# A change to a kernel

A Trainium2 kernel in raw Bass. Each change is traced through the code before it is run; then its result is given, and at the end why.

## The inputs

From the reference program:

~~~python
D_MODEL = 1024
BATCH = 1
SEQ = 2048
DEPTH = 1
D_MIX = D_MODEL
ATTN_WIDTH = D_MIX // 2
SSM_WIDTH = D_MIX - ATTN_WIDTH
QK_NOPE_DIM = 128
QK_ROPE_DIM = 64
V_HEAD_DIM = 128
N_ATTN_HEADS = ATTN_WIDTH // V_HEAD_DIM
Q_RANK = D_MODEL // 4
KV_RANK = D_MODEL // 8
ROPE_THETA = 10000.0
Q_BLOCK = 128
SSM_GROUP_CH = 16
SSM_GROUPS = SSM_WIDTH // SSM_GROUP_CH
SSM_STATE = 64
DT_MIN = 1e-3
DT_MAX = 1e-1
EPS = 1e-6
SPLITS = (Q_RANK, KV_RANK, QK_ROPE_DIM, ATTN_WIDTH, SSM_WIDTH, SSM_WIDTH)
D_IN = sum(SPLITS)
CTX_LEN = 256
GRID_W = 64
HEAD_DIM = 64
ATTN_HEADS = 8
ATTN_KV_HEADS = 2
GQA_GROUP = ATTN_HEADS // ATTN_KV_HEADS
RET_HEADS = 4
RET_QK_DIM = 64
RET_V_DIM = 128
ATTN_WIDTH_2 = ATTN_HEADS * HEAD_DIM
RET_WIDTH = RET_HEADS * RET_V_DIM
MIX_WIDTH = ATTN_WIDTH_2 + RET_WIDTH
PROJ_SIZES = (ATTN_WIDTH_2, ATTN_KV_HEADS * HEAD_DIM, ATTN_KV_HEADS * HEAD_DIM,
              RET_HEADS * RET_QK_DIM, RET_HEADS * RET_QK_DIM, RET_WIDTH, RET_WIDTH)
N_GROUPS = 4
def setup_inputs(seed=0):
    out = dict(first_inputs(seed))
    for name, value in second_inputs(seed + 1).items():
        if name != "x":
            out[name + "_2"] = value
    return out
def setup_inputs(seed=0):
    import zlib
    import numpy as np
    out = dict(_drawn_inputs(seed))
    spreads = {}
    factors = {'s5_lam_re': 64.0,
     'b_glu': 8.0,
     'ctx_2': 4.735,
     'c_ctx_2': 4.066,
     'b_ada_2': 6.044,
     'norm1_g_2': 5.173,
     'attn_q_norm_2': 8.0,
     'attn_k_norm_2': 8.0,
     'ret_gn_g_2': 8.0,
     'ret_gn_b_2': 8.0,
     'norm2_g_2': 4.031,
     'moe_b_grp_2': 8.0,
     'moe_b_exp_2': 27.973}
    for name, (base, spread) in spreads.items():
        noise = np.random.default_rng([zlib.crc32(name.encode()), seed]).standard_normal(out[name].shape)
        drawn = base * np.exp(spread * noise) if base else spread * noise
        out[name] = jnp.asarray(drawn.astype(out[name].dtype))
    for name, factor in factors.items():
        out[name] = (out[name] * factor).astype(out[name].dtype)
    return out
~~~

## The kernel

This version passes the check below. Parts that the changes do not touch are left out, as marked.

~~~python
import math
from contextlib import ExitStack
import numpy as np
import concourse.bass as bass
from concourse import mybir
F32 = mybir.dt.float32
I32 = mybir.dt.int32
F32R = mybir.dt.float32r
ALU = mybir.AluOpType
ACT = mybir.ActivationFunctionType
AX_X = mybir.AxisListType.X
ds = bass.ds
P = 128
# ... lines 14 to 17 left out
NT = SEQ // P
EPS = 1e-6
QR, KVR, RD = 256, 128, 64
# ... lines 21 to 27 left out
NCH = SEQ // T8
NG, GC, NS = 32, 16, 64
# ... lines 30 to 34 left out
def bcast(ap, shape):
    return ap.to_broadcast(shape)
# ... lines 37 to 76 left out
        for sem in self.cleared:
            self.nc.release_semaphore(sem)
        self.spent.extend(self.sems)
    def sb(self, name, shape, dt=F32):
        return self.ctx.enter_context(self.nc.sbuf_tensor(f"{self.stage}_{name}", shape, dt))
    def ps(self, name, shape=(P, BANK), dt=F32):
        return self.ctx.enter_context(self.nc.psum_tensor(f"{self.stage}_{name}", list(shape), dt))
    def sem(self, name):
        self.sems.append(self.nc.alloc_semaphore(f"{self.stage}_{name}"))
        return self.sems[-1]
def in_turn(eng, sem):
    n = [0]
    def do(ins):
        n[0] += 1
        ins.then_inc(sem, 1)
        eng.wait_ge(sem, n[0])
# ... lines 93 to 103 left out
GB = 8
DG = 2 * GB
HG = GB // 2
NDG = 2 * NG
POWERS = T8 + 1
TABLES = ("Bb", "Cf", "Bf", "Cb")
def project_1(nc, I, D, C):
    with ExitStack() as ctx:
# ... lines 112 to 150 left out
        S = {n: k.sem(n) for n in names}
        x_loaded, stored_1, stored_2 = ([k.sem(f"{n}{b}") for b in range(2)] for n in ("x_loaded", "stored_1_", "stored_2_"))
        w_cols = [(0, ZC)] + [(ZC + n * AW, ZC + (n + 1) * AW) for n in range(3)]
        w_loaded = [k.sem(f"w_loaded{n}") for n in range(4)]
# ... lines 155 to 411 left out
        def _(dve):
# ... lines 413 to 415 left out
            def rotate(i, src, dst, heads):
                shape = [P, heads, half]
# ... lines 418 to 433 left out
            def rope_angles():
                shape = [P, NT, RD // 2]
# ... lines 436 to 442 left out
            def power_angles():
                shape = [P, NDG, POWERS]
# ... lines 445 to 476 left out
            def bases():
                shape = [P, NDG, GC]
# ... lines 479 to 493 left out
            def table(c):
                q, what = c // 4, TABLES[c % 4]
                shape = [P, GB, POWERS, GC]
# ... lines 497 to 514 left out
            def angles(m):
                shape = [P, HG, NCH]
# ... lines 517 to 607 left out
def attention(nc, I, C, M, stage, copied, heads, dv, key_tiles, scale, nope, key_sets, sets_of_head, value_parts, parts_of_head, load_query,
              query_dmas, values, out):
    with ExitStack() as ctx:
# ... lines 611 to 643 left out
        S = {n: k.sem(n) for n in names}
# ... lines 645 to 647 left out
        stored = [k.sem(f"stored{b}") for b in range(2)]
# ... lines 649 to 706 left out
        def _(pool):
# ... lines 708 to 725 left out
            def modulation(t):
# ... lines 727 to 732 left out
                shape = [P, 2, KC, P]
# ... lines 734 to 954 left out
def s5(nc, I, D, C, M):
    TURNS = NG // HG
    HD2 = 2 * HG
    with ExitStack() as ctx:
# ... lines 959 to 974 left out
        S = {n: k.sem(n) for n in names}
# ... lines 976 to 1167 left out
        def _(dve):
# ... lines 1169 to 1189 left out
            shape = [GC, NG, GC]
# ... lines 1191 to 1198 left out
def mix_1(nc, I, D, C, M):
    with ExitStack() as ctx:
# ... lines 1201 to 1225 left out
        S = {n: k.sem(n) for n in names}
        loaded, x_loaded, stored, y_loaded = ([k.sem(f"{n}{b}") for b in range(2)] for n in ("loaded", "x_loaded", "stored", "y_loaded"))
# ... lines 1228 to 1329 left out
                dve.scalar_tensor_tensor(flat(tha), flat(tha), 1.0, GA[b][:], ALU.add, ALU.mult).then_inc(S["step"], 1)
# ... lines 1331 to 1340 left out
                dve.tensor_tensor(a[:], a[:], thg[:], ALU.mult).then_inc(S["step"], 1)
# ... lines 1342 to 1381 left out
        def _(act):
# ... lines 1383 to 1390 left out
            def tile(t):
# ... lines 1392 to 1408 left out
                act.activation(sd_a[:], ss_a[:], ACT.Sqrt, bias=eps4[:], scale=4 / AW).then_inc(S["std_ready"], 1)
# ... lines 1410 to 1419 left out
                act.activation(CH[b][:, 0:SM, :].rearrange("p a b -> p (a b)"), pTr[:], ACT.Copy).then_inc(S["ca_ready"], 1)
                act.wait_ge(S["cs_ready"], i + 1)
                act.activation(CH[b][:, SM:KC, :], CS[:], ACT.Copy).then_inc(S["cs_high"], 1)
# ... lines 1423 to 1426 left out
            def weights_high(chunks):
                for c in chunks:
                    act.activation(WH[:, c, :], low_part(c).bitcast(F32), ACT.Copy, scale=out_g[:, c:c + 1]).then_inc(S["w_high"], 1)
# ... lines 1430 to 1488 left out
HR, RV = 4, 128
CTX = 256
NC2 = CTX // P
RW = HR * RV
QA, KA, RQ = HA * HD, HKV * HD, HR * HD
PROJ = QA + 2 * KA + 2 * RQ + 2 * RW
BANKS2 = ((0, 512), (512, 1024), (1024, 1280), (1280, 1792), (1792, 2304))
EARLY = 1
def project_2(nc, I, D, C, M):
    with ExitStack() as ctx:
# ... lines 1499 to 1506 left out
        Z = k.sb("Z", [P, NH + 2 * HR, HD])
        ZR = k.sb("ZR", [P, NH + 2 * HR, HD])
        t1, t2 = k.sb("t1", [P, NH + 2 * HR, HD // 2]), k.sb("t2", [P, NH + 2 * HR, HD // 2])
# ... lines 1510 to 1520 left out
        names = """weights_loaded turn ssq_done std_ready rstd_ready h_ready hT_ps hT_ready z_ps zq_moved zk_moved zr_moved v_moved g_moved
            hss_done hsd_ready hr_ready zn_ready roped tr_ps tr_moved sq_ready rope_1 kr_moved w_high w_split hT_full hT_low v_stored t_stored""".split()
        S = {n: k.sem(n) for n in names}
        x_loaded = [M["x_first_loaded"], k.sem("x_loaded1")]
        w_loaded = M["w_in_2_loaded"] + [k.sem(f"w_loaded{n}") for n in range(EARLY, len(BANKS2))]
# ... lines 1526 to 1547 left out
        def _(sp):
# ... lines 1549 to 1558 left out
            for n in range(EARLY, len(BANKS2)):
                lo, hi = BANKS2[n]
                sp.dma_start(low_part(n).bitcast(F32), w_view[:, :, lo:hi]).then_inc(w_loaded[n], 16)
            def store(t):
# ... lines 1563 to 1567 left out
                sp.dma_start(D["vr"].rearrange("(h p) x -> p h x", p=P)[:, :, ds(t.i * RV, RV)], VR[:].rearrange("p (h d) -> p h d", d=RV)).then_inc(S["v_stored"], 16)
                sp.dma_start(D["gr"].rearrange("(h p) x -> p h x", p=P)[:, :, ds(t.i * RV, RV)], GR[:].rearrange("p (h d) -> p h d", d=RV)).then_inc(S["v_stored"], 16)
# ... lines 1570 to 1636 left out
        def _(act):
            def square_sum(t):
# ... lines 1639 to 1644 left out
                act.activation(std[b][:], ssq[b][:], ACT.Sqrt, bias=C["eps"][:], scale=1 / DM).then_inc(S["std_ready"], 1)
            def modulate(t):
# ... lines 1647 to 1655 left out
                act.activation(HH[b][:], HF[:], ACT.Copy).then_inc(S["hT_ready"], 1)
            def tile(t):
# ... lines 1658 to 1665 left out
                act.activation(VR[:], pZ[3][:], ACT.Copy).then_inc(S["v_moved"], 1)
# ... lines 1667 to 1669 left out
                act.activation(GR[:], pZ[4][:], ACT.Copy).then_inc(S["g_moved"], 1)
# ... lines 1671 to 1673 left out
            def moves(t):
                for n in range(3):
# ... lines 1676 to 1680 left out
                    act.activation(dst.rearrange("p a b -> p (a b)"), (pR, pT[0], pT[1])[n][:, 0:width], ACT.Copy).then_inc(S["tr_moved"], 1)
            act.sem_inc(S["tr_moved"], 1)
            def weights_high(n):
                lo, hi = BANKS2[n]
                act.wait_ge(w_loaded[n], 16)
                act.activation(WH[:, :, lo:hi], low_part(n).bitcast(F32), ACT.Copy).then_inc(S["w_high"], 1)
# ... lines 1687 to 1696 left out
        def _(dve):
            half = HD // 2
            def normalise(t):
                i, b = t.i, t.b
                dve.wait_ge(S["std_ready"], i + 1)
# ... lines 1702 to 1708 left out
            def tile(t):
# ... lines 1710 to 1722 left out
                dve.tensor_copy(Z[:, NH:NH + HR, :].rearrange("p h d -> p (h d)"), pZ[1][:, 2 * KA:BANK]).then_inc(S["zk_moved"], 1)
                dve.wait_ge(S["z_ps"], 5 * i + 3)
                dve.tensor_copy(Z[:, NH + HR:NH + 2 * HR, :].rearrange("p h d -> p (h d)"), pZ[2][:, 0:RQ]).then_inc(S["zr_moved"], 1)
                if not is_last(t):
                    low(after(t))
            def norm_rope(t):
# ... lines 1729 to 1739 left out
                dve.tensor_tensor(Z[:, 0:NH, :], Z[:, 0:NH, :], bcast(hr[:].unsqueeze(2), [P, NH, HD]), ALU.mult).then_inc(S["zn_ready"], 1)
                dve.wait_ge(S["zn_ready"], 2 * i + 1)
                dve.tensor_tensor(Z[:, 0:HA, :], Z[:, 0:HA, :], bcast(gq[:].unsqueeze(1), [P, HA, HD]), ALU.mult)
                dve.tensor_tensor(Z[:, HA:NH, :], Z[:, HA:NH, :], bcast(gk[:].unsqueeze(1), [P, HKV, HD]), ALU.mult).then_inc(S["zn_ready"], 1)
                dve.wait_ge(S["zn_ready"], 2 * i + 2)
                all_h = NH + 2 * HR
# ... lines 1746 to 1749 left out
                else:
                    shape = [P, all_h, half]
                    c = bcast(cos[:, ds(i, 1), :], shape)
                    s = bcast(sin[:, ds(i, 1), :], shape)
# ... lines 1754 to 1762 left out
                dve.tensor_scalar(KR[:], ZR[:, NH + HR:all_h, :].rearrange("p h d -> p (h d)"), 1.0, None, ALU.mult).then_inc(S["kr_moved"], 1)
# ... lines 1764 to 1775 left out
def attention_2(nc, C, D):
# ... lines 1777 to 1786 left out
    scale = HD ** -0.5
    with ExitStack() as ctx:
# ... lines 1789 to 1807 left out
        names = """v_loaded v_ones k_zeros k_rows k_split k_high q_zeros q_high_act q_high q_split max_ps maxed top_ready row_ps row_ready
            v_high v_low p_high p_low s_ps p_ready o_ps rec_ready o_ready zeros_ready yb_zeroed""".split()
        S = {n: k.sem(n) for n in names}
        k_loaded = [k.sem(f"k_loaded{g}") for g in range(HKV)]
        q_loaded = [k.sem(f"q_loaded{b}") for b in range(2)]
        stored = [k.sem(f"stored{b}") for b in range(2)]
        block = ctx.enter_context(nc.Block())
        @block.sync
        def _(sp):
# ... lines 1817 to 1832 left out
            for i in range(NT):
# ... lines 1834 to 1837 left out
                sp.dma_start(D["ao2"].rearrange("(h p) t -> p h t", p=HD)[:, :, i * P:(i + 1) * P], OT[i % 2][:]).then_inc(stored[i % 2], 16)
            for b in range(2):
                sp.wait_ge(stored[b], 16 * (NT // 2))
            sp.wait_ge(S["yb_zeroed"], 16 * (NB - SURE))
        @block.gpsimd
        def _(pool):
# ... lines 1844 to 1846 left out
            for g in range(HKV):
                pool.memset(KL[g][0:HD, :].bitcast(F32), 0.0).then_inc(S["k_zeros"], 1)
            pool.wait_ge(S["k_zeros"], HKV)
# ... lines 1850 to 1862 left out
        def _(pe):
# ... lines 1864 to 1883 left out
            def max_to_row(u):
# ... lines 1885 to 1889 left out
                tr.then_inc(S["row_ps"], 1)
            def scores(t):
# ... lines 1892 to 1902 left out
                pe.matmul(pB[t % 2][:], KL[g][:, tile], QA2[i % 2][:, heads, :], start=False, stop=True).then_inc(S["s_ps"], 1)
            def apply(t):
# ... lines 1905 to 1916 left out
                pe.matmul(pO[u % 2][:], VH[:, j, g, :], low, start=False, stop=last).then_inc(S["o_ps"], 1)
# ... lines 1918 to 1933 left out
        def _(act):
            def row(u):
                c = u * TURNS + NG2
                i, g = divmod(u, HKV)
                act.wait_ge(S["row_ps"], u + 1)
                if u < 2 * HKV:
                    act.wait_ge(S["q_zeros"], 2)
                else:
                    act.wait_ge(S["s_ps"], (u - 2 * HKV + 1) * KT2)
                act.activation(QA2[i % 2][0:1, g * G4:(g + 1) * G4, :].rearrange("p h t -> p (h t)"), pA[c % 2][0:1, 0, :], ACT.Copy).then_inc(S["row_ready"], 1)
            def high_values(g):
                act.activation(VH[:, :, g, :], V1[:, :, g, :], ACT.Copy).then_inc(S["v_high"], 1)
            act.wait_ge(q_loaded[0], 32)
            act.activation(QA2[0][HD:P], RQ[0][HD:P], ACT.Copy).then_inc(S["q_high_act"], 1)
            for g in range(HKV):
                act.wait_ge(k_loaded[g], 32)
                act.activation(KH[g][:], KX[g][:], ACT.Copy).then_inc(S["k_high"], 1)
# ... lines 1951 to 1955 left out
            for t in range(STEPS):
                u, j = divmod(t, KT2)
                act.wait_ge(S["s_ps"], t + 1)
                if t >= RING:
                    act.wait_ge(S["o_ps"], t - RING + 1)
                act.activation(PT[:, t % RING, :], pB[t % 2][:], ACT.Exp, scale=scale).then_inc(S["p_ready"], 1)
                act.wait_ge(S["p_ready"], t + 1)
                act.activation(PH[:, t % RING, :], PT[:, t % RING, :], ACT.Copy).then_inc(S["p_high"], 1)
# ... lines 1964 to 1966 left out
        def _(dve):
# ... lines 1968 to 1970 left out
            def split_queries(i):
                b = i % 2
                dve.wait_ge(q_loaded[b], 32 * (i // 2 + 1))
                if i >= 2:
                    dve.wait_ge(S["s_ps"], (i - 1) * HKV * KT2)
# ... lines 1976 to 1992 left out
            def top_of(u):
                dve.wait_ge(S["maxed"], (u + 1) * NG2)
                if u >= 2:
                    dve.wait_ge(S["row_ps"], u - 1)
                dve.tensor_reduce(top[u % 2][:], part[:], AX_X, ALU.max, negate=True).then_inc(S["top_ready"], 1)
            def finish(u):
                i, g = divmod(u, HKV)
                o = pO[u % 2]
                dve.wait_ge(S["o_ps"], (u + 1) * KT2)
# ... lines 2002 to 2005 left out
                if g == 0 and i >= 2:
                    dve.wait_ge(stored[i % 2], 16 * (i // 2))
# ... lines 2008 to 2024 left out
                if g == 0 and i + 1 < NT:
                    split_queries(i + 1)
            finish(UNITS - 1)
def retention(nc, I, D, C, M):
    with ExitStack() as ctx:
        k = Kit(nc, ctx, "r", C["spent"])
        NTT = NT + NC2
        GRP = NT // 4
        TURNS = 1 + 2 * GRP
        expo = k.sb("expo", [P, 5, P])
        ecol = k.sb("ecol", [P, 5])
        dec, neg, e, l1, lg = (k.sb(n, [P, HR, 3]) for n in ("dec", "neg", "e", "l1", "lg"))
        cols = k.sb("cols", [P, HR, 5])
        DT, DB, XI = (k.sb(n, [P, HR, P]) for n in ("DT", "DB", "XI"))
        gn = k.sb("gn", [P, HR, 2, RV])
        Q, K_ = ([k.sb(f"{n}{b}", [P, SEQ]) for b in range(2)] for n in ("Q", "K"))
        KT = [k.sb(f"KT{b}", [P, NTT, HD]) for b in range(2)]
# ... lines 2042 to 2048 stand in the diff
        W = [k.sb(f"W{b}", [P, KC, BANK]) for b in range(2)]
        alone = k.sb("alone", [P, KC, P])
        b_row, g2, row = (k.sb(n, [P, DM]) for n in ("b_row", "g2", "row"))
# ... lines 2052 to 2062 stand in the diff
            return TURNS * h + r
        def turn_s(h, j):
# ... lines 2065 to 2071 stand in the diff
                b = h % 2
                sp.dma_start(KT[b][:].rearrange("p n d -> p (n d)"), D["krt"][h * P:(h + 1) * P, :]).then_inc(kv_loaded[b], 16)
                sp.dma_start(V[b][:].rearrange("p n d -> p (n d)"), D["vr"][h * P:(h + 1) * P, :]).then_inc(kv_loaded[b], 16)
            def load_qk(h):
                b = h % 2
                for half in range(2):
# ... lines 2078 to 2084 stand in the diff
                sp.dma_start(b_row[:], I["b_rows"][:, h, :]).then_inc(S["loaded_b"], 16)
            def store(h):
                sp.wait_ge(S["out_ready"], h + 1)
                sp.dma_start(D["ret"][h * P:(h + 1) * P, :], O[h % 2][:].rearrange("p n d -> p (n d)")).then_inc(stored[h % 2], 16)
            sp.dma_start(dec[:], I["ret_decay"]).then_inc(S["loaded_d"], 16)
            sp.dma_start(ecol[:], I["ret_ecol"]).then_inc(S["loaded_d"], 16)
            sp.dma_start(expo[:], I["ret_expo"]).then_inc(S["loaded_d"], 16)
            load_kv(0)
            sp.wait_ge(S["k_zeros"], 2)
            load_qk(0)
            load_w(0)
            load_w(1)
            load_gate(0)
            load_bias(0)
            sp.dma_start(gn[:], I["ret_gn"]).then_inc(S["loaded_n"], 16)
            sp.dma_start(g2[:], I["g2_row"]).then_inc(S["loaded_n"], 16)
            load_kv(1)
            load_qk(1)
            for h in range(HR):
                if h + 1 < HR:
                    for n in range(2):
                        sp.wait_ge(S["row_ps"], 2 * h + n + 1)
                        load_w(2 * h + 2 + n)
                if h >= 1:
                    store(h - 1)
                sp.wait_ge(S["row_ready"], h + 1)
                sp.dma_start(D["gates"][:, h * DM:(h + 1) * DM], row[:]).then_inc(S["row_stored"], 16)
                if h + 1 < HR:
                    load_bias(h + 1)
                if h + 2 < HR:
                    sp.wait_ge(S["o_ps"], GRP * (h + 1))
# ... lines 2116 to 2122 stand in the diff
                sp.wait_ge(stored[b], 16 * (HR // 2))
            sp.wait_ge(S["row_stored"], 16 * HR)
        @block.scalar
        def _(act):
            act.wait_ge(S["neg_ready"], 1)
            act.activation(e[:], neg[:], ACT.Exp).then_inc(S["e_ready"], 1)
            act.wait_ge(S["e_ready"], 1)
            act.activation(l1[:], e[:], ACT.Ln, bias=C["one"][:]).then_inc(S["l_ready"], 1)
            act.wait_ge(S["lg_ready"], 1)
            for h in range(HR):
                act.activation(cols[:, h, 0:2], ecol[:, 0:2], ACT.Exp, scale=lg[:, h, 0:1])
                act.activation(cols[:, h, 2:4], ecol[:, 2:4], ACT.Exp, scale=lg[:, h, 1:2])
                a = act.activation(cols[:, h, 4:5], ecol[:, 4:5], ACT.Exp, scale=lg[:, h, 2:3])
            a.then_inc(S["cols_ready"], 1)
            for h in range(HR):
                act.activation(DT[:, h, :], expo[:, 0, :], ACT.Exp, scale=lg[:, h, 0:1])
                act.activation(DB[:, h, :], expo[:, 1, :], ACT.Exp, scale=lg[:, h, 1:2])
                a = act.activation(XI[:, h, :], expo[:, 4, :], ACT.Exp, scale=lg[:, h, 2:3])
            a.then_inc(S["exps_ready"], 1)
            def states_moved(h):
                act.wait_ge(S["u_ps"], (1 + GRP) * h + 1)
                if h:
                    act.wait_ge(S["o_ps"], GRP * h)
                src = pX[turn_u(h, 0) % 2]
                act.activation(SS[0:HD, 0, :], src[0:HD, 0:RV], ACT.Copy)
                act.activation(SS[HD:P, NT - 1, :], src[HD:P, 0:RV], ACT.Copy).then_inc(S["u_moved"], 1)
                for j in range(GRP):
                    act.wait_ge(S["u_ps"], (1 + GRP) * h + j + 2)
                    act.activation(UU[:, 4 * j:4 * j + 4, :].rearrange("p a b -> p (a b)"), pX[turn_u(h, j + 1) % 2][:], ACT.Copy).then_inc(S["u_moved"], 1)
            def normalised(h):
                act.wait_ge(S["stats_ready"], 2 * h + 1)
                act.activation(sd[:], aggr[:, :, 1], ACT.Sqrt, bias=C["eps"][:]).then_inc(S["std_ready"], 1)
                act.wait_ge(S["stats_ready"], 2 * h + 2)
                if h >= 2:
                    act.wait_ge(stored[h % 2], 16 * (h // 2))
                for n in range(NT):
                    a = act.activation(O[h % 2][:, n, :], pO[n // 4][:, n % 4 * RV:(n % 4 + 1) * RV], ACT.Identity,
                                       bias=shift[:, n:n + 1], scale=rs[:, n:n + 1])
# ... lines 2161 to 2170 stand in the diff
                    normalised(h - 1)
                gate(h)
            normalised(HR - 1)
        @block.vector
        def _(dve):
            do = in_turn(dve, S["step"])
            scale = HD ** -0.5
            for b in range(2):
                dve.memset(K_[b][HD:P, :], 0.0).then_inc(S["k_zeros"], 1)
            dve.wait_ge(S["loaded_d"], 48)
            do(dve.tensor_scalar(neg[:], dec[:], -1.0, None, ALU.mult))
            dve.tensor_tensor(neg[:], neg[:], dec[:], ALU.min).then_inc(S["neg_ready"], 1)
            dve.tensor_copy(alone[:], bcast(M["cs"][:, :, 0:1], [P, KC, P])).then_inc(S["alone_ready"], 1)
            dve.wait_ge(S["l_ready"], 1)
            do(dve.tensor_scalar(lg[:], dec[:], 0.0, None, ALU.min))
            dve.tensor_tensor(lg[:], lg[:], l1[:], ALU.subtract).then_inc(S["lg_ready"], 1)
            dve.wait_ge(S["cols_ready"], 1)
            do(dve.tensor_scalar(cols[:, :, 0:4], cols[:, :, 0:4], scale, None, ALU.mult))
            def keys(h):
                x = KT[h % 2]
                dve.wait_ge(kv_loaded[h % 2], 32 * (h // 2 + 1))
                if h:
                    dve.wait_ge(S["u_ps"], (1 + GRP) * h)
# ... lines 2194 to 2196 left out
                last.then_inc(S["kz_ready"], 1)
            def states(h):
                dve.wait_ge(S["u_moved"], (1 + GRP) * (h + 1))
# ... lines 2200 to 2205 left out
                d.then_inc(S["states_ready"], 1)
            def queries(h):
                dve.wait_ge(qk_loaded[h % 2], 48 * (h // 2 + 1))
                if h:
                    dve.wait_ge(S["o_ps"], GRP * h)
                q = Q[h % 2][:].rearrange("p (n i) -> p n i", i=P)
                dve.tensor_tensor(QX[:], q, bcast(XI[:, h:h + 1, :], [P, NT, P]), ALU.mult).then_inc(S["qx_ready"], 1)
            def decayed(h):
                for j in range(GRP):
                    dve.wait_ge(S["s_ps"], GRP * h + j + 1)
                    dve.tensor_tensor(ST[:, 4 * j:4 * j + 4, :], pX[turn_s(h, j) % 2][:].rearrange("p (a b) -> p a b", a=4),
                                      bcast(DT[:, h:h + 1, :], [P, 4, P]), ALU.mult).then_inc(S["s_moved"], 1)
            def modulation_row(h):
                dve.wait_ge(S["row_ps"], 2 * h + 2)
                dve.wait_ge(S["loaded_b"], 16 * (h + 1))
                if h:
                    dve.wait_ge(S["row_stored"], 16 * h)
                if h == 2:
                    do(dve.tensor_tensor(row[:], pR[:].rearrange("p a b -> p (a b)"), b_row[:], ALU.add))
                    dve.scalar_tensor_tensor(row[:], row[:], 1.0, g2[:], ALU.add, ALU.mult).then_inc(S["row_ready"], 1)
                else:
                    dve.tensor_tensor(row[:], pR[:].rearrange("p a b -> p (a b)"), b_row[:], ALU.add).then_inc(S["row_ready"], 1)
            def statistics(h):
                for n in range(NT):
                    if n % 4 == 0:
                        dve.wait_ge(S["o_ps"], GRP * h + n // 4 + 1)
                    last = dve.bn_stats(stats[:, n, :], pO[n // 4][:, n % 4 * RV:(n % 4 + 1) * RV])
                do(last)
# ... lines 2234 to 2253 stand in the diff
                do(dve.scalar_tensor_tensor(x[:], x[:], scale, bcast(expo[:, j:j + 1, :], [P, HR, P]), ALU.mult, ALU.mult))
            do(dve.tensor_tensor(DT[:], DT[:], DB[:], ALU.add))
            for h in range(HR):
                states(h)
                queries(h)
                decayed(h)
                if h:
                    gated(h - 1)
                if h + 1 < HR:
                    keys(h + 1)
                modulation_row(h)
                statistics(h)
            gated(HR - 1)
        @block.tensor
        def _(pe):
            def free(c):
                if c >= 2:
                    h, r = divmod(c - 2, TURNS)
                    if r < 1 + GRP:
                        pe.wait_ge(S["u_moved"], (1 + GRP) * h + r + 1)
                    else:
                        pe.wait_ge(S["s_moved"], GRP * h + r - GRP)
            def products(h):
                v = V[h % 2]
                pe.wait_ge(S["kz_ready"], h + 1)
                pe.wait_ge(kv_loaded[h % 2], 32 * (h // 2 + 1))
                free(turn_u(h, 0))
                for c in range(NC2):
                    mm = pe.matmul(pX[turn_u(h, 0) % 2][:, 0:RV], KZ[:, NT + c, :], v[:, NT + c, :], start=c == 0, stop=c == NC2 - 1)
                mm.then_inc(S["u_ps"], 1)
                for j in range(GRP):
                    free(turn_u(h, j + 1))
                    for n in range(4 * j, 4 * j + 4):
                        mm = pe.matmul(pX[turn_u(h, j + 1) % 2][:, n % 4 * RV:(n % 4 + 1) * RV], KZ[:, n, :], v[:, n, :], start=True, stop=True)
                    mm.then_inc(S["u_ps"], 1)
            def scores(h, j):
# ... lines 2290 to 2293 left out
                mm.then_inc(S["s_ps"], 1)
            def row_piece(h, n):
                pe.wait_ge(w_loaded[n], 16 * (h + 1))
# ... lines 2297 to 2300 left out
                mm.then_inc(S["row_ps"], 1)
            def outputs(h):
                v = V[h % 2]
                pe.wait_ge(S["qx_ready"], h + 1)
                pe.wait_ge(S["states_ready"], h + 1)
                for j in range(GRP):
                    pe.wait_ge(S["s_moved"], GRP * h + j + 1)
                    if h:
                        pe.wait_ge(S["normed"], GRP * (h - 1) + j + 1)
                    for n in range(4 * j, 4 * j + 4):
                        o = pO[j][:, n % 4 * RV:(n % 4 + 1) * RV]
                        pe.matmul(o, ST[:, n, :], v[:, n, :], start=True, stop=False)
                        mm = pe.matmul(o, QX[:, n, :], SS[:, n, :], start=False, stop=True)
                    mm.then_inc(S["o_ps"], 1)
            pe.wait_ge(S["k_zeros"], 2)
            pe.wait_ge(S["alone_ready"], 1)
            for h in range(HR):
                products(h)
                pe.wait_ge(qk_loaded[h % 2], 48 * (h // 2 + 1))
# ... lines 2320 to 2331 left out
NBT = NB + 2
# ... lines 2333 to 2336 left out
def mix_2(nc, I, D, C, M):
    with ExitStack() as ctx:
# ... lines 2339 to 2349 left out
        shift, scale = k.sb("shift", [P, DM]), k.sb("scale", [P, DM])
# ... lines 2351 to 2356 left out
        names = """weights_loaded turn ct_ps ct_ready m_ps gated x2_ready ssq_done std_ready rstd_ready xh_ready h_ps h_ready l_ps l_moved w_high w_split a_high a_split ct_split scaled""".split()
        S = {n: k.sem(n) for n in names}
        loaded, a_loaded, x_loaded, stored = ([k.sem(f"{n}{b}") for b in range(2)] for n in ("loaded", "a_loaded", "x_loaded", "stored"))
        w_loaded = [k.sem(f"w_loaded{h}") for h in range(2)]
# ... lines 2361 to 2369 left out
        def _(sp):
            wait = waiting_sp(sp, S["turn"])
            for b in range(2):
                sp.sem_inc(stored[b], 32)
            def load(t):
                b = t.b
                sp.dma_start(RT[b][:].rearrange("p (h d) -> p h d", d=RV), D["ret"].rearrange("(h p) x -> p h x", p=P)[:, :, ds(t.i * RV, RV)]).then_inc(loaded[b], 16)
# ... lines 2377 to 2382 left out
            def load_weight(h):
                sp.dma_start(w_out[:, :, h * BANK:(h + 1) * BANK], w_view[:, :, h * BANK:(h + 1) * BANK]).then_inc(w_loaded[h], 16)
# ... lines 2385 to 2398 left out
            def store(t):
                wait(S["xh_ready"], t.i + 1)
                sp.dma_start(D["x2"][t.tokens(), :], X2[t.b][:]).then_inc(stored[t.b], 16)
                sp.dma_start(D["h"][t.tokens(), :], XH[t.b][:]).then_inc(stored[t.b], 16)
# ... lines 2403 to 2415 left out
            for b in range(2):
                sp.wait_ge(stored[b], 32 + 32 * (NT // 2))
# ... lines 2418 to 2472 left out
        def _(act):
            def modulate(t):
                if not t.first:
                    act.wait_ge(S["l_ps"], t.i)
                for half in range(2):
                    act.wait_ge(S["h_ps"], 2 * t.i + half + 1)
                    act.activation(HT[:, 4 * half:4 * half + 4, :].rearrange("p a b -> p (a b)"), pH[half][:], ACT.Copy).then_inc(S["h_ready"], 1)
            def branches_moved(t):
# ... lines 2481 to 2484 left out
                act.activation(CH[b][:, 0:QA // P, :], CA[b][:], ACT.Copy).then_inc(S["a_high"], 1)
                act.wait_ge(S["ct_ps"], i + 1)
                act.activation(CH[b][:, QA // P:KC, :].rearrange("p a b -> p (a b)"), pT[:], ACT.Copy).then_inc(S["ct_ready"], 1)
            def tile(t):
# ... lines 2489 to 2496 left out
                act.activation(std[:], ssq[:], ACT.Sqrt, bias=C["eps"][:], scale=1 / DM).then_inc(S["std_ready"], 1)
            def weights_high(h):
                act.wait_ge(w_loaded[h], 16)
                for c in range(KC):
                    act.activation(WH[:, c, h * BANK:(h + 1) * BANK], w_out[:, c, h * BANK:(h + 1) * BANK], ACT.Copy).then_inc(S["w_high"], 1)
# ... lines 2502 to 2508 left out
        def _(dve):
# ... lines 2510 to 2523 left out
            def tile(t):
# ... lines 2525 to 2528 left out
                dve.wait_ge(stored[b], 32 * t.n + 32)
# ... lines 2530 to 2535 left out
                dve.wait_ge(S["std_ready"], i + 1)
# ... lines 2537 to 2550 left out
def dispatch(nc, I, D, C, M):
    with ExitStack() as ctx:
# ... lines 2553 to 2560 left out
        within, before, place = (k.sb(n, [P, NT, NE]) for n in ("within", "before", "place"))
        rev4, rev8, blocks_c, upper, token, rows = (M["constants"][n] for n in DISPATCH_CONSTANTS)
        mult = k.sb("mult", [P, NE, NT])
# ... lines 2564 to 2572 left out
        names = "loaded exp1_in exp1 exp2_in exp2 step chosen ranks first_known w_loaded tokens_in rows_in listed".split()
        S = {n: k.sem(n) for n in names}
# ... lines 2575 to 2579 left out
        def _(sp):
# ... lines 2581 to 2583 left out
            for n in ("gate", "up"):
                src = I["moe_w_" + n].rearrange("e (p k) n -> p e (k n)", p=P)
                sp.dma_start(M["W"][n][0][:].unsqueeze(1), src[:, ds(first, 1), :]).then_inc(S["w_loaded"], 16)
            sp.wait_ge(S["w_loaded"], 32)
# ... lines 2588 to 2607 left out
        def _(dve):
            do = in_turn(dve, S["step"])
            tt = lambda out, a, b, op: do(dve.tensor_tensor(out, a, b, op))
            dve.wait_ge(M["constants_loaded"], 16 * len(DISPATCH_CONSTANTS))
            def first_of(out, values, top, rev, scratch, n):
                shape = [P, NT, n]
                tt(scratch, values, bcast(top.unsqueeze(2), shape), ALU.is_equal)
                tt(scratch, scratch, bcast(rev[:].unsqueeze(1), shape), ALU.mult)
                do(dve.tensor_reduce(s1["w"][:], scratch, AX_X, ALU.max))
                tt(out, scratch, bcast(s1["w"][:].unsqueeze(2), shape), ALU.is_equal)
            gmax = s1["gmax"][:]
            do(dve.tensor_reduce(gmax, gl, AX_X, ALU.max))
            dve.tensor_tensor(g1[0][:], gl, bcast(gmax.unsqueeze(2), [P, NT, NGRP]), ALU.subtract).then_inc(S["exp1_in"], 1)
# ... lines 2621 to 2624 left out
            for g in range(NGRP):
                d = dve.tensor_tensor(e4[:, :, g, :], el[:, :, g, :], bcast(g1[1][:, :, g:g + 1], [P, NT, EPG]), ALU.mult)
# ... lines 2627 to 2636 left out
            for oh, m in ((oh1, M1), (oh2, M2)):
                for g in range(NGRP):
                    d = dve.tensor_tensor(m[:, :, g * EPG:(g + 1) * EPG], oh[:], bcast(g1[1][:, :, g:g + 1], [P, NT, EPG]), ALU.mult)
# ... lines 2640 to 2654 left out
            tt(cmp_[:], bcast(cnt[:].unsqueeze(2), [P, NE, NT]), mult[:], ALU.is_gt)
# ... lines 2656 to 2660 left out
            tt(place[:], place[:], bcast(start[:].unsqueeze(1), [P, NT, NE]), ALU.add)
# ... lines 2662 to 2665 left out
            tt(cmpb[:], bcast(blocks_c[:].unsqueeze(2), [P, NBT, NE]), bcast(last[:].unsqueeze(1), [P, NBT, NE]), ALU.is_ge)
# ... lines 2667 to 2677 left out
            shape = [P, 2 * NT, NBT]
            tt(in_block[:], bcast(flat(of_block).unsqueeze(2), shape), bcast(blocks_c[:].unsqueeze(1), shape), ALU.is_equal)
            for n in range(2):
                d = dve.tensor_tensor(in_block[:, n * NT:(n + 1) * NT, :], in_block[:, n * NT:(n + 1) * NT, :],
                                      bcast(token[:].unsqueeze(2), [P, NT, NBT]), ALU.mult)
            d.then_inc(S["tokens_in"], 1)
            for q in range(4):
                js = slice(8 * q, 8 * q + 8)
                dve.tensor_tensor(in_row[:, js, :], bcast(flat(of_row)[:, js].unsqueeze(2), [P, 8, P]), bcast(rows[:].unsqueeze(1), [P, 8, P]),
# ... lines 2687 to 2689 left out
def experts(nc, I, D, C, M):
    with ExitStack() as ctx:
# ... lines 2692 to 2694 left out
        W = M["W"]
# ... lines 2696 to 2705 left out
        names = "turn t_ps xt_high xt_low g_ps u_ps th_ready silu_ready hh_ready ht_ps ht_high ht_low d_ps y_ready".split()
        S = {n: k.sem(n) for n in names}
        w_high, w_low = ({n: k.sem(f"{what}_{n}") for n in kinds} for what in ("w_high", "w_low"))
        w_loaded = {n: [k.sem(f"w_loaded_{n}{b}") for b in range(len(W[n]))] for n in kinds}
        x_loaded, stored = ([k.sem(f"{n}{b}") for b in range(2)] for n in ("x_loaded", "stored"))
# ... lines 2711 to 2719 left out
        def raw_loaded(n, t):
            return (w_loaded["up"][t.b], 16 * t.n + 16) if n == "up" else (w_loaded[n][0], 16 * t.i + 16)
        @block.sync
        def _(sp):
            wait = waiting_sp(sp, S["turn"])
            for b in range(2):
                sp.sem_inc(stored[b], 16)
# ... lines 2727 to 2733 left out
            def store(t):
                wait(S["y_ready"], t.i + 2)
                sp.dma_start(D["yb"][ds(t.i * P, P), :], Y[t.b][:]).then_inc(stored[t.b], 16)
            for n in ("gate", "up"):
                sp.sem_inc(w_loaded[n][0], 16)
# ... lines 2739 to 2746 left out
            def skipped(t):
                i, before = t.i, t.before()
                wait(w_loaded["down"][0], 16 * i)
                sp.sem_inc(w_loaded["down"][0], 16)
                wait(w_loaded["up"][1 - t.b], 16 * after(t).n)
                sp.sem_inc(w_loaded["up"][1 - t.b], 16)
                wait(stored[before.b], 16 * before.n + 16)
                sp.sem_inc(stored[before.b], 16)
                wait(w_loaded["gate"][0], 16 * i + 32)
                sp.sem_inc(w_loaded["gate"][0], 16)
            tiles_in_use(sp, NB, in_use, tile, skipped)
            sp.wait_ge(w_loaded["gate"][0], 16 * (NB + 2))
            sp.wait_ge(w_loaded["up"][0], 16 * (NB // 2 + 1))
            sp.wait_ge(w_loaded["up"][1], 16 * (NB // 2 + 1))
            sp.wait_ge(w_loaded["down"][0], 16 * NB)
# ... lines 2762 to 2767 left out
            sp.wait_ge(stored[0], 16 + 16 * (NB // 2 + 1))
            sp.wait_ge(stored[1], 16 + 16 * (NB // 2))
# ... lines 2770 to 2782 left out
        def _(pe):
# ... lines 2784 to 2813 left out
            def tile(t):
# ... lines 2815 to 2833 left out
                gate_up(t, pU, "up", XH, WL, last=True).then_inc(S["u_ps"], 1)
            def skipped(t):
                i = t.i
                pe.wait_ge(S["u_ps"], i)
# ... lines 2838 to 2844 left out
                pe.sem_inc(S["u_ps"], 1)
# ... lines 2846 to 2853 left out
        def _(act):
            def high(n, t):
                act.wait_ge(*raw_loaded(n, t))
                act.activation(WH[n][:], raw(n, t)[:], ACT.Copy).then_inc(w_high[n], 1)
            def move(t):
                act.wait_ge(S["t_ps"], t.i + 1)
                act.activation(XH[t.b][:].rearrange("p a b -> p (a b)"), pT[:].rearrange("p a b -> p (a b)"), ACT.Copy).then_inc(S["xt_high"], 1)
            def move_hidden(t):
                act.wait_ge(S["ht_ps"], t.i + 1)
                act.wait_ge(S["d_ps"], t.i + 1)
                act.activation(HTH[:].rearrange("p a b -> p (a b)"), pH[:], ACT.Copy).then_inc(S["ht_high"], 1)
            def results(t):
                act.wait_ge(stored[t.b], 16 * t.n + 16)
                act.wait_ge(S["d_ps"], t.i + 2)
                act.activation(Y[t.b][:], pD[:].rearrange("p a b -> p (a b)"), ACT.Copy).then_inc(S["y_ready"], 1)
            def tile(t):
                i = t.i
                if not t.first:
                    act.wait_ge(S["u_ps"], i)
# ... lines 2873 to 2878 left out
                act.activation(TH[:], pG[:], ACT.Tanh, scale=0.5).then_inc(S["th_ready"], 1)
# ... lines 2880 to 2953 left out
def combine(nc, I, D, C, M, out):
    with ExitStack() as ctx:
        k = Kit(nc, ctx, "c", C["spent"])
        DEEP = 8
# ... lines 2958 to 2965 left out
        S = {n: k.sem(n) for n in names}
        y1_loaded, y2_loaded, stored = ([k.sem(f"{n}{b}") for b in range(DEEP)] for n in ("y1_loaded", "y2_loaded", "stored"))
# ... lines 2968 to 3027 left out
                dve.scalar_tensor_tensor(Y1[b][:], X2[i], rstd[:, i:i + 1], final_g[:], ALU.mult, ALU.mult).then_inc(S["out_ready"], 1)
# ... lines 3029 to 3040 left out
    D = {}
# ... lines 3042 to 3049 left out
        D[name] = nc.dram_tensor("between_" + name, [rows, cols], F32, kind="Internal").ap()
# ... lines 3051 to 3118 left out
    I = {n: c(inp[n][0]) for n in ("x", "w_in", "w_uq", "w_ukv", "w_glu", "w_out")}
# ... lines 3120 to 3153 left out
        I[n] = c(inp[n + "_2"][0])
# ... lines 3155 to 3179 left out
    I = {n: nc.dram_tensor("in_" + n, a.shape, mybir.dt.from_np(a.dtype), kind="ExternalInput").ap() for n, a in arrays.items()}
# ... lines 3181 to 3184 left out
~~~

## The check

Each version is built for the chip and then run in the instruction-level simulator with its race detector on. The run must end, and the outputs must be finite and agree with the reference within bounds. A version can fail by a data race, a semaphore race, a deadlock, NaN or inf, wrong values, a read of memory that it has not written, or a refusal by the build. The simulator fills memory that was never written with NaN and refuses most reads of bytes that still belong to an earlier tile.

## Change 1, to the kernel above

~~~diff
--- before.py
+++ after.py
@@ -2042,7 +2042,8 @@
         V = [k.sb(f"V{b}", [P, NTT, RV]) for b in range(2)]
         O = [k.sb(f"O{b}", [P, NT, RV]) for b in range(2)]
         KZ = k.sb("KZ", [P, NTT, 2 * HD])
-        G, TG = k.sb("G", [P, NT, RV]), k.sb("TG", [P, NT, RV])
+        G = [k.sb(f"G{b}", [P, NT, RV]) for b in range(2)]
+        TG = k.sb("TG", [P, NT, RV])
         QX, UU, SS, ST = (k.sb(n, [P, NT, P]) for n in ("QX", "UU", "SS", "ST"))
         stats, aggr = k.sb("stats", [P, NT, 6]), k.sb("aggr", [P, NT, 2])
         sd, rs, shift = (k.sb(n, [P, NT]) for n in ("sd", "rs", "shift"))
@@ -2052,11 +2053,11 @@
         pX = [k.ps(f"pX{b}") for b in range(2)]
         pR = k.ps("pR", (P, 2, BANK))
         pO = [k.ps(f"pO{b}") for b in range(GRP)]
-        names = """loaded_d loaded_n loaded_g loaded_b k_zeros neg_ready e_ready l_ready lg_ready exps_ready step cols_ready kz_ready u_ps u_moved
-            s_ps s_moved qx_ready states_ready o_ps normed stats_ready std_ready gate_ready tg_ready out_ready alone_ready row_ps
+        names = """loaded_d loaded_n loaded_b k_zeros neg_ready e_ready l_ready lg_ready exps_ready step cols_ready kz_ready u_ps u_moved
+            s_ps s_moved qx_ready states_ready o_ps normed stats_ready std_ready gate_ready gn_halved gate_times tg_ready shift_gated tg_gained out_ready alone_ready row_ps
             row_ready row_stored""".split()
         S = {n: k.sem(n) for n in names}
-        kv_loaded, qk_loaded, w_loaded, stored = ([k.sem(f"{n}{b}") for b in range(2)] for n in ("kv_loaded", "qk_loaded", "w_loaded", "stored"))
+        kv_loaded, qk_loaded, w_loaded, stored, g_loaded = ([k.sem(f"{n}{b}") for b in range(2)] for n in ("kv_loaded", "qk_loaded", "w_loaded", "stored", "g_loaded"))
         block = ctx.enter_context(nc.Block())
         w_view = I["w_ada"].rearrange("(k p) n -> p k n", p=P)
         def turn_u(h, r):
@@ -2065,7 +2066,20 @@
             return TURNS * h + 1 + GRP + j
         @block.gpsimd
         def _(pool):
+            shape = [P, NT, RV]
             k.clear_spent(pool)
+            pool.wait_ge(S["gn_halved"], 1)
+            for h in range(HR):
+                g = G[h % 2][:]
+                if h < HR - 1:
+                    pool.wait_ge(S["gate_ready"], h + 1)
+                    pool.tensor_tensor(TG[:], TG[:], g, ALU.mult).then_inc(S["gate_times"], 1)
+                    pool.wait_ge(S["gate_times"], h + 1)
+                    pool.tensor_tensor(TG[:], TG[:], g, ALU.add).then_inc(S["tg_ready"], 1)
+                pool.wait_ge(S["tg_ready"], h + 1)
+                pool.tensor_tensor(g, TG[:], bcast(gn[:, h, 1:2, :], shape), ALU.mult).then_inc(S["shift_gated"], 1)
+                pool.wait_ge(S["shift_gated"], h + 1)
+                pool.tensor_tensor(TG[:], TG[:], bcast(gn[:, h, 0:1, :], shape), ALU.mult).then_inc(S["tg_gained"], 1)
         @block.sync
         def _(sp):
             def load_kv(h):
@@ -2078,7 +2092,7 @@
                     sp.dma_start(Q[b][half * HD:(half + 1) * HD, :], D["qkr"][h * HD:(h + 1) * HD, 0:SEQ]).then_inc(qk_loaded[b], 16)
                 sp.dma_start(K_[b][0:HD, :], D["qkr"][RQ + h * HD:RQ + (h + 1) * HD, 0:SEQ]).then_inc(qk_loaded[b], 16)
             def load_gate(h):
-                sp.dma_start(G[:].rearrange("p n d -> p (n d)"), D["gr"][h * P:(h + 1) * P, 0:NT * RV]).then_inc(S["loaded_g"], 16)
+                sp.dma_start(G[h % 2][:].rearrange("p n d -> p (n d)"), D["gr"][h * P:(h + 1) * P, 0:NT * RV]).then_inc(g_loaded[h % 2], 16)
             def load_w(n):
                 sp.dma_start(W[n % 2][:], w_view[:, :, 2 * DM + n * BANK:2 * DM + (n + 1) * BANK]).then_inc(w_loaded[n % 2], 16)
             def load_bias(h):
@@ -2116,7 +2130,8 @@
                     load_kv(h + 2)
                     load_qk(h + 2)
                 if h + 1 < HR:
-                    sp.wait_ge(S["tg_ready"], h + 1)
+                    if h:
+                        sp.wait_ge(S["out_ready"], h)
                     load_gate(h + 1)
             store(HR - 1)
             for b in range(2):
@@ -2161,10 +2176,13 @@
                     if n % 4 == 3:
                         a.then_inc(S["normed"], 1)
             def gate(h):
-                act.wait_ge(S["loaded_g"], 16 * (h + 1))
+                act.wait_ge(g_loaded[h % 2], 16 * (h // 2 + 1))
                 if h:
                     act.wait_ge(S["out_ready"], h)
-                act.activation(TG[:], G[:], ACT.Tanh, scale=0.5).then_inc(S["gate_ready"], 1)
+                act.activation(TG[:], G[h % 2][:], ACT.Tanh, scale=0.5).then_inc(S["gate_ready"], 1)
+                if h == 0:
+                    act.wait_ge(S["loaded_n"], 32)
+                    act.activation(gn[:], gn[:], ACT.Copy, scale=0.5).then_inc(S["gn_halved"], 1)
             for h in range(HR):
                 states_moved(h)
                 if h:
@@ -2234,20 +2252,18 @@
                 for n in range(NT):
                     last = dve.bn_aggr(aggr[:, n, :], stats[:, n, :])
                 last.then_inc(S["stats_ready"], 1)
-                dve.wait_ge(S["gate_ready"], h + 1)
-                dve.scalar_tensor_tensor(TG[:], TG[:], 1.0, G[:], ALU.add, ALU.mult).then_inc(S["tg_ready"], 1)
+                if h == HR - 1:
+                    dve.wait_ge(S["gate_ready"], h + 1)
+                    dve.scalar_tensor_tensor(TG[:], TG[:], 1.0, G[h % 2][:], ALU.add, ALU.mult).then_inc(S["tg_ready"], 1)
                 dve.wait_ge(S["std_ready"], h + 1)
                 do(dve.reciprocal(rs[:], sd[:]))
                 dve.scalar_tensor_tensor(shift[:], aggr[:, :, 0], -1.0, rs[:], ALU.mult, ALU.mult).then_inc(S["stats_ready"], 1)
             def gated(h):
                 o = O[h % 2][:]
-                if h == 0:
-                    dve.wait_ge(S["loaded_n"], 32)
                 dve.wait_ge(S["normed"], GRP * (h + 1))
-                dve.wait_ge(S["tg_ready"], h + 1)
-                do(dve.tensor_tensor(o, o, bcast(gn[:, h, 0:1, :], [P, NT, RV]), ALU.mult))
-                do(dve.tensor_tensor(o, o, bcast(gn[:, h, 1:2, :], [P, NT, RV]), ALU.add))
-                dve.scalar_tensor_tensor(o, o, 0.5, TG[:], ALU.mult, ALU.mult).then_inc(S["out_ready"], 1)
+                dve.wait_ge(S["tg_gained"], h + 1)
+                do(dve.tensor_tensor(o, o, TG[:], ALU.mult))
+                dve.tensor_tensor(o, o, G[h % 2][:], ALU.add).then_inc(S["out_ready"], 1)
             keys(0)
             dve.wait_ge(S["exps_ready"], 1)
             for j, x in ((2, DT), (3, DB)):
~~~

### Trace

1. The diff, in order.
   - `G` becomes two buffers `G0`, `G1`, each [P, NT, RV]. `TG` stays single.
   - New semaphores: `gn_halved`, `gate_times`, `shift_gated`, `tg_gained` and the pair `g_loaded`. `loaded_g` goes.
   - gpsimd gets a loop over h. It forms TG for h < 3, then G = TG·gn[1] and TG = TG·gn[0].
   - `load_gate` targets `G[h % 2]`. Before `load_gate(h + 1)`, sync waits for `out_ready` ≥ h when h ≥ 1, in place of `tg_ready`.
   - scalar `gate` reads `G[h % 2]`, and at h = 0 halves `gn`.
   - vector `statistics` forms TG only at h = 3.
   - vector `gated` loses the `loaded_n` and `tg_ready` waits, gains `tg_gained`, and computes O·TG + G.

2. Space. Does 8192 more bytes per partition fit? The sum in bytes:
   - expo 2560, ecol 20, the five small ones 240, cols 80: 2900.
   - DT/DB/XI 6144 and gn 4096: 13140.
   - Q and K_ 32768: 45908. KT 9216: 55124. V 18432: 73556. O 16384: 89940. KZ 9216: 99156.
   - G and TG 24576: 123732. QX/UU/SS/ST 32768: 156500. stats, aggr, sd, rs, shift 704: 157204.
   - W 32768: 189972. alone 4096: 194068. b_row/g2/row 12288: 206356.

   The Trainium skill's SBUF page gives about 208 KiB usable, so about 6,500 remain. Tensors living outside this stage (`C["eps"]`, `C["one"]`, `M["cs"]` and whatever else is live) are allocated in left-out lines. The full total cannot be formed. The printed part fits, and a residual risk stands.

3. Semaphores: five more than before. This stage holds 33 named and 10 paired, against 256 in the core. Earlier ones are cleared and released by the kit. Nothing printed points to exhaustion.

4. Is `gn` read before it is loaded and halved? sync issues `gn` and `g2` on `loaded_n`, with nothing ahead of them but `k_zeros` ≥ 2, which vector's first memsets supply. scalar waits `loaded_n` ≥ 32, halves in place and increments `gn_halved`. gpsimd waits `gn_halved` ≥ 1 before its first op. Vector no longer touches `gn`.

5. The removed `loaded_n` wait also covered `g2`, read by vector in `modulation_row(2)`. Who orders that now? Vector runs `gated(0)` in iteration 1, waiting `tg_gained` ≥ 1. That increment follows gpsimd's wait on `gn_halved`, which follows scalar's wait for 32. The chain reaches both DMAs before iteration 2.

6. gpsimd, trip h = 0.
   - It waits `gate_ready` ≥ 1 (Tanh done, G[0] loaded).
   - TG·g increments `gate_times` to 1, which is waited.
   - TG + g increments `tg_ready` to 1, which is waited.
   - G[0] = TG·gn[:,0,1] increments `shift_gated` to 1, which is waited.
   - TG·gn[:,0,0] increments `tg_gained` to 1.

   The Trainium skill's GPSIMD page says consecutive Pool instructions are no barrier between cores. Here each dependent pair has a wait. The overwrite of G[0] follows `tg_ready`, hence both reads of it. The overwrite of TG follows `shift_gated`.

7. Trip h = 1. scalar's `gate(1)` waits `g_loaded[1]` ≥ 16 and `out_ready` ≥ 1 before writing TG. `out_ready` 1 comes from the last op of `gated(0)`. The earlier op there reads TG and is waited through `do`, and `tg_gained` ≥ 1 closed gpsimd's last write. TG has no overlap between heads.

8. Last trip, h = 3. Vector makes TG after `gate_ready` ≥ 4 and raises `tg_ready` to 4. Could that increment satisfy gpsimd's wait for 3? `gate_ready` 4 needs `out_ready` 3, which is `gated(2)`. That needs `tg_gained` 3, issued only after gpsimd passed `tg_ready` ≥ 3. The mixed incrementers are ordered. gpsimd then waits for 4 and overwrites G[1], which vector has finished reading.

9. Gate loads.
   - `load_gate(1)` goes to untouched G[1], with no wait needed.
   - `load_gate(2)` in sync's iteration 1 rewrites G[0] after `out_ready` ≥ 1. Vector's final G[0] read carries that increment, and gpsimd's and scalar's uses precede it.
   - `load_gate(3)` rewrites G[1] after `out_ready` ≥ 2.
   - scalar waits 16, 16, 32, 32 over h = 0..3. The second DMA on each semaphore is issued after the first wait passed, so partial increments cannot mix.

10. What else did the dropped `gate_ready` wait in `statistics(h)` protect? Only TG and G there.
    - `aggr` is rewritten in `statistics(h)` after `std_ready` ≥ h was waited one head earlier, so the Sqrt read is over.
    - `shift` and `rs` are rewritten after `gated(h-1)` waited `normed` ≥ 4h.

    Those lines stay.

11. Deadlock check. `gated(0)` needs `normed` 4 and `tg_gained` 1.
    - scalar reaches `gate(0)` after `states_moved(0)`, needing G[0] and `loaded_n`, both already issued.
    - scalar then runs `states_moved(1)`, whose products need `keys(1)`, issued by vector before `statistics(0)`. `normalised(0)` follows.
    - `gate(1)` waits `out_ready` 1, which needs only items above it.
    - sync's `store(0)` waits `out_ready` 1. The G[1] load was issued before that, in iteration 0.
    - At h = 3 vector runs `gated(2)` before waiting `gate_ready` 4, so the order agrees with scalar.
    - `normalised(2)` waits `stored[0]` ≥ 16, from `store(0)`, long issued.

    No cycle appears. The PE lines on row pieces are left out but are unchanged.

12. Values. Formerly (O·g + b)·0.5·T with T = (tanh+1)·G. Now T·0.5b is put in G, T·0.5g in TG, and O·TG + G is the same. t·G + G in place of (t+1)·G adds a rounding near 1e-7·|G|, too small to matter beside fp32 error elsewhere. The sum reads G after `tg_gained`, which follows `shift_gated`.

13. Operand rules. gpsimd touches only SBUF, fp32, with a broadcast in1 of the form vector used before. The Copy with scale over `gn` has three free dims, contiguous. G and TG start on all 128 partitions, so quadrants match.

14. Weighing. No fault is found in the printed lines. The riskiest access is gpsimd's in-place overwrite of `G[h % 2]`, closed by `pool.wait_ge(S["tg_ready"], h + 1)` ahead of it and `sp.wait_ge(S["out_ready"], h)` before the reload. The remaining doubt is the SBUF total, with about 6,500 bytes for unseen tensors. A pass is forecast.

Verdict before the run: it passes the check (chance of passing: 85 in 100).

### Result

The version passed the check.

## Why change 1 passed

A near version failed with a semaphore race:

~~~text
SemaphoreRace: SP (I-21823) increments semaphore 200:r_loaded_g from 32 to 48 and is not ordered after Activation (I-21922)'s wait for it >= 32, which can be met by SP (I-21806) (incremented it to 32) and also by this update: on hardware the wait may pass after either.
~~~

From that version to this one:

~~~diff
--- before.py
+++ after.py
@@ -2054,9 +2054,9 @@
         pR = k.ps("pR", (P, 2, BANK))
         pO = [k.ps(f"pO{b}") for b in range(GRP)]
-        names = """loaded_d loaded_n loaded_g loaded_b k_zeros neg_ready e_ready l_ready lg_ready exps_ready step cols_ready kz_ready u_ps u_moved
+        names = """loaded_d loaded_n loaded_b k_zeros neg_ready e_ready l_ready lg_ready exps_ready step cols_ready kz_ready u_ps u_moved
             s_ps s_moved qx_ready states_ready o_ps normed stats_ready std_ready gate_ready gn_halved gate_times tg_ready shift_gated tg_gained out_ready alone_ready row_ps
             row_ready row_stored""".split()
         S = {n: k.sem(n) for n in names}
-        kv_loaded, qk_loaded, w_loaded, stored = ([k.sem(f"{n}{b}") for b in range(2)] for n in ("kv_loaded", "qk_loaded", "w_loaded", "stored"))
+        kv_loaded, qk_loaded, w_loaded, stored, g_loaded = ([k.sem(f"{n}{b}") for b in range(2)] for n in ("kv_loaded", "qk_loaded", "w_loaded", "stored", "g_loaded"))
         block = ctx.enter_context(nc.Block())
         w_view = I["w_ada"].rearrange("(k p) n -> p k n", p=P)
@@ -2093,5 +2093,5 @@
                 sp.dma_start(K_[b][0:HD, :], D["qkr"][RQ + h * HD:RQ + (h + 1) * HD, 0:SEQ]).then_inc(qk_loaded[b], 16)
             def load_gate(h):
-                sp.dma_start(G[h % 2][:].rearrange("p n d -> p (n d)"), D["gr"][h * P:(h + 1) * P, 0:NT * RV]).then_inc(S["loaded_g"], 16)
+                sp.dma_start(G[h % 2][:].rearrange("p n d -> p (n d)"), D["gr"][h * P:(h + 1) * P, 0:NT * RV]).then_inc(g_loaded[h % 2], 16)
             def load_w(n):
                 sp.dma_start(W[n % 2][:], w_view[:, :, 2 * DM + n * BANK:2 * DM + (n + 1) * BANK]).then_inc(w_loaded[n % 2], 16)
@@ -2177,5 +2177,5 @@
                         a.then_inc(S["normed"], 1)
             def gate(h):
-                act.wait_ge(S["loaded_g"], 16 * (h + 1))
+                act.wait_ge(g_loaded[h % 2], 16 * (h // 2 + 1))
                 if h:
                     act.wait_ge(S["out_ready"], h)
~~~

The riskiest place was the early gate load. The old `sp.wait_ge(S["tg_ready"], h + 1)` put `load_gate(h + 1)` after `gate(h)` had passed its wait. It became `out_ready` ≥ h, so from the gate chain `load_gate(2)` needs only `out_ready` 1, which `gated(0)` gives; sync's other waits before it, on `row_ps`, `row_ready` and `o_ps`, are unchanged. Scalar's `gate(1)` may not yet have passed its load wait.

The near version shared one `loaded_g`. Loads 0, 1 and 2 take it to 16, 32 and 48, and `gate(1)` waits for 32. The message names exactly this: the increment "from 32 to 48" is not ordered after the wait for 32. Nor is it ordered after load 1's increment, which that wait counts. The race comes from the message, and the DMA page of the Trainium skill gives the chip side: two DMAs in flight on one semaphore can meet a wait before the first has landed.

The per-buffer pair `g_loaded[h % 2]` closes it. `gate(1)` waits on `g_loaded[1]` ≥ 16, and only load 1 feeds that before load 3. Load 2 raises `g_loaded[0]` to 32 after `out_ready` 1, which follows `gate(0)`. Load 3 follows `out_ready` 2, which follows `gate(1)`. The `G[h % 2]` buffers reuse the same order: gpsimd's write is read by vector's last op in `gated`, whose increment is `out_ready`.

The trace in hindsight. The forecast was right. Step 9 decided it: it gave the waits 16, 16, 32, 32 and noted that each second DMA on a semaphore is issued after the first wait passed. It did not state the contrast that a single semaphore would have failed. The byte sum recounts to 206356 with about 6,500 left, and the semaphores to 33 named and 10 paired, five more than before. Step 2 rested on left-out allocations, and step 3 on partly printed release code; the pass settles both doubts for the build. Step 11 leaned on left-out tensor lines. The tiny rounding change in step 12 stayed within the check's bounds.

To carry over. When a load is double-buffered and its issue wait is loosened, check for each load whether the consumer's wait on the previous load must already have passed, or the previous load's increment must already have come. If neither holds, a semaphore shared by both buffers can be met by the wrong DMA, and one per buffer closes it.
